# A change to a kernel

A Trainium2 kernel in raw Bass. Each change is traced through the code before it is run; then its result is given, and at the end why.

## The inputs

From the reference program:

~~~python
D_MODEL = 1024
BATCH = 1
SEQ = 512
DEPTH = 1
CHUNK = 64
HEAD_DIM = 64
A_HEADS = 4
IDX_HEADS = 4
IDX_DIM = 64
TOPK_MAX = 256
A_QBLOCK = 64
B_HEADS = 4
B_PREV_CHUNKS = 8
B_REL_PAST = 256
B_REL_FUTURE = CHUNK - 1
B_REL_SIZE = B_REL_PAST + B_REL_FUTURE + 1
C_HEADS = 4
C_KV_HEADS = 2
WINDOW = 128
C_PREV_CHUNKS = WINDOW // CHUNK - 1
D_HEADS = 4
SB_QBLOCK = 128
T5_BUCKETS = 32
T5_MAX_DIST = 128
T5_HEADS = A_HEADS + C_HEADS
N_BRANCH = 4
BRANCH_WIDTH = 4 * HEAD_DIM
D_FF = -(-(8 * D_MODEL) // (3 * 256)) * 256
ALPHA = (2 * DEPTH) ** 0.25
BETA = (8 * DEPTH) ** -0.25
LN_EPS = 1e-5
NEG_INF = -1e30
IN_WIDTH = sum(IN_SIZES)
kernel_name = 'hybrid_chunk_streaming_block'
_drawn_inputs = setup_inputs
def setup_inputs(seed: int = 0) -> dict:
    key = jax.random.key(seed)
    ks = jax.random.split(key, 14)
    def nrm(k, shape, scale):
        return jax.random.normal(k, shape, jnp.float32) * scale
    return {
        'x': nrm(ks[0], (BATCH, SEQ, D_MODEL), 1.0),
        'w_in': nrm(ks[1], (DEPTH, D_MODEL, IN_WIDTH), D_MODEL ** -0.5),
        'rel_bias_b': nrm(ks[2], (DEPTH, B_REL_SIZE, B_HEADS), 0.5),
        'sinks_c': nrm(ks[3], (DEPTH, C_HEADS), 1.0),
        'w_branch': nrm(ks[4], (DEPTH, N_BRANCH, BRANCH_WIDTH, D_MODEL), BETA * BRANCH_WIDTH ** -0.5),
        'w_out': nrm(ks[5], (DEPTH, D_MODEL, D_MODEL), BETA * D_MODEL ** -0.5),
        'ln_mix_g': 1.0 + nrm(ks[6], (DEPTH, D_MODEL), 0.02),
        'ln_mix_b': nrm(ks[7], (DEPTH, D_MODEL), 0.02),
        'w_ffn_in': nrm(ks[8], (DEPTH, D_MODEL, 2 * D_FF), D_MODEL ** -0.5),
        'w_ffn_out': nrm(ks[9], (DEPTH, D_FF, D_MODEL), BETA * D_FF ** -0.5),
        'ln_ffn_g': 1.0 + nrm(ks[10], (DEPTH, D_MODEL), 0.02),
        'ln_ffn_b': nrm(ks[11], (DEPTH, D_MODEL), 0.02),
        't5_table': nrm(ks[12], (T5_BUCKETS, T5_HEADS), 0.5),
    }
def setup_inputs(seed=0):
    import zlib
    import numpy as np
    out = dict(_drawn_inputs(seed))
    spreads = {}
    factors = {'rel_bias_b': 5.977,
     'sinks_c': 22.656,
     'ln_mix_b': 2.751,
     'ln_ffn_g': 8.556,
     'ln_ffn_b': 8.278,
     't5_table': 3.354}
    for name, (base, spread) in spreads.items():
        noise = np.random.default_rng([zlib.crc32(name.encode()), seed]).standard_normal(out[name].shape)
        drawn = base * np.exp(spread * noise) if base else spread * noise
        out[name] = jnp.asarray(drawn.astype(out[name].dtype))
    for name, factor in factors.items():
        out[name] = (out[name] * factor).astype(out[name].dtype)
    return out
~~~

## The kernel

This version passes the check below. Parts that the changes do not touch are left out, as marked.

~~~python
from contextlib import ExitStack
import concourse.bass as bass
from concourse import mybir
SEQ, D_MODEL = 512, 1024
P = 128
HEAD = 64
HEADS = 4
D_FF = 2816
ALPHA = 2.0 ** 0.25
LN_EPS = 1e-5
TOPK = 128
NEG = -1e30
TAKEN = -3e38
SCALE = HEAD ** -0.5
# ... lines 15 to 17 left out
CHUNK_LEN = 64
KT = D_MODEL // P
TOK = SEQ // P
CHUNK_COLS = 2048
CW = CHUNK_COLS // KT
FT = D_FF // P
PAIRS = D_FF // CW
# ... lines 25 to 32 stand in the diff
    SLOTS += [("G", (_b, j)) for j in range(4)] + [("W", _b)]
SLOTS[-2], SLOTS[-1] = SLOTS[-1], SLOTS[-2]
EARLY = 6
N_SLOTS = len(SLOTS)
PIECES = [(0, 1), (1, 2)] + [(k, k + 2) for k in range(2, KT, 2)]
OUT0 = N_SLOTS
# ... lines 39 to 50 stand in the diff
def score_place(kind, r):
    if kind == "C":
        return [(0, 0, 0, 128), (0, 128, 0, 256), (1, 0, 128, 256), (1, 256, 256, 256)][r]
    return [(1, 384, 0, 128), (2, 0, 0, 256), (1, 0, 0, 384), (0, 0, 0, 512)][r]
# ... lines 55 to 58 left out
def bank_width(kind, b):
    return ([512, 384] if kind == "C" else [512, 512, 256])[b]
# ... lines 61 to 74 left out
def score_banks_before(n):
    return sum(banks_of(k) for k, _, _ in UNITS[:n])
def stage2_banks_before(n):
    return sum(banks_of(k) for k, _, _ in UNITS[:n] if k != "I")
def soft_before(n):
    return sum(k in "ABC" for k, _, _ in UNITS[:n])
def d_before(n):
    return sum(k == "D" for k, _, _ in UNITS[:n])
def pv_before(n):
    return sum(k != "I" for k, _, _ in UNITS[:n])
# ... lines 85 to 88 left out
for _c in range(N_SLOTS):
    if SLOTS[_c] == ("W", BRANCH_ORDER[-1]):
        EMPTIED_BY += ["dve"] * EARLY + ["act"] * (8 - EARLY)
    else:
# ... lines 93 to 98 stand in the diff
    f32, f32r, bf16 = mybir.dt.float32, mybir.dt.float32r, mybir.dt.bfloat16
    ACT, ALU, AX = mybir.ActivationFunctionType, mybir.AluOpType, mybir.AxisListType
    K = 1024
    base = -(-nc.sbuf_base // 32) * 32
    def at(name, offset, shape, dt):
        return nc.alloc_sbuf_tensor_at(name, shape, dt, offset=base + int(offset))
# ... lines 105 to 109 left out
    R = 80 * K
# ... lines 111 to 116 left out
    bias = {"A": at("bias_a", R + 53 * K, [P, HEADS, 512], f32),
            "B": at("bias_b", R + 61 * K, [P, HEADS, 512], f32),
            "C": at("bias_c", R + 69 * K, [P, HEADS, 256], f32)}
    probs = at("probs", R + 73 * K, [P, 1280], f32)
    probsT = at("probsT", R + 78 * K, [P, 1280], f32)
    pT_hi = at("pT_hi", R + 78 * K, [P, 1280], f32r)
    pT_lo, v_odd, o_sum = {}, {}, {}
    for kinds, first, summed in (("D", R + 88 * K, R + 95 * K), ("B", R + 28 * K, R + 46 * K), ("CA", R + 61 * K, R + 46 * K)):
        for kind in kinds:
# ... lines 126 to 147 left out
    M = R + 120 * K
    ident = at("ident", M, [P, P], f32)
    ident_bf = at("ident_bf", M + 512, [P, P], bf16)
    not_causal = at("not_causal", M + 768, [P, P], bf16)
    small = M + 1024
    v_even = at("v_stack_0", small + 24 * 32, [P, TOK, P], f32r)
    top = small + 24 * 32 + 2048
    places = {}
    for kinds, even_first, odd in (("ID", R + 36 * K, R + 98 * K), ("B", R + 36 * K, R + 22 * K),
# ... lines 157 to 164 stand in the diff
    sink_bc = tiny("sink_bc", 0, [P, HEADS])
    row_max = tiny("row_max", 1, [P, TOK])
    neg_max = tiny("neg_max", 2, [P, TOK])
    row_sum = tiny("row_sum", 3, [P, TOK])
    row_inv = tiny("row_inv", 4, [P, TOK])
    sink_exp = tiny("sink_exp", 5, [P, TOK])
# ... lines 171 to 182 left out
    VL = SEQ + P
    vec_dram = nc.dram_tensor("bias_vectors", (3 * HEADS, VL), f32, kind="Internal").ap()
    ctx = ExitStack()
    with ctx:
        banks = [ctx.enter_context(nc.psum_tensor(f"bank{i}", [P, 512], f32)) for i in range(8)]
        prod, score, obank = banks[0:4], banks[4:7], banks[7]
        def sem(name):
            return ctx.enter_context(nc.semaphore(name))
# ... lines 191 to 193 left out
        x_loaded = [sem(f"x_loaded{i}") for i in range(len(PIECES))]
        sink_loaded, resid_loaded = sem("sink_loaded"), sem("resid_loaded")
        ln1_loaded, ln2_loaded, cols_loaded = sem("ln1_loaded"), sem("ln2_loaded"), sem("cols_loaded")
        tables_loaded, vec_stored, bias_loaded = sem("tables_loaded"), sem("vec_stored"), sem("bias_loaded")
        stored = sem("stored")
        pool_step, consts_ready, bias_ready = sem("pool_step"), sem("consts_ready"), sem("bias_ready")
        x_hi_ready, x_lo_ready = sem("x_hi_ready"), sem("x_lo_ready")
        hi_ready, lo_ready = sem("hi_ready"), sem("lo_ready")
        out_chunk_done, ffn_chunk_done, merged = sem("out_chunk_done"), sem("ffn_chunk_done"), sem("merged")
        tile_done, act_emptied, dve_emptied = sem("tile_done"), sem("act_emptied"), sem("dve_emptied")
# ... lines 204 to 210 stand in the diff
        o_part_ready, o_sum_ready = sem("o_part_ready"), sem("o_sum_ready")
        act_step, dve_step = sem("act_step"), sem("dve_step")
        y_hi_ready, y_lo_ready = sem("y_hi_ready"), sem("y_lo_ready")
        mix_done, mean_ready, squares_ready = sem("mix_done"), sem("mean_ready"), sem("squares_ready")
        var_ready, root_ready = sem("var_ready"), sem("root_ready")
        rstd_ready, norm_ready = sem("rstd_ready"), sem("norm_ready")
        turned, x1t_ready = sem("turned"), sem("x1t_ready")
        x1_hi_ready, x1_lo_ready, x1_scaled = sem("x1_hi_ready"), sem("x1_lo_ready"), sem("x1_scaled")
        gate_done, up_done = sem("gate_done"), sem("up_done")
        tanh_ready, gated, hidden_ready, h_hi_ready, h_lo_ready = (
            sem("tanh_ready"), sem("gated"), sem("hidden_ready"), sem("h_hi_ready"), sem("h_lo_ready"))
        ffn_done, out_ready, norm_half_ready = sem("ffn_done"), sem("out_ready"), sem("norm_half_ready")
        block = ctx.enter_context(nc.Block())
        def head_rows(kind, h):
# ... lines 225 to 227 left out
            if kind == "I":
                return t[:, h // 2], t[:, 2], HEAD * (h % 2)
            return t[:, h // 2], t[:, 2 + h // 2], HEAD * (h % 2)
# ... lines 231 to 236 stand in the diff
        def value_stack(n):
            return v_odd[UNITS[n][0]] if n % 2 else v_even
        def bias_keys(kind, h, width):
            return bias[kind][:, h, 0:width][:, ::-1]
# ... lines 241 to 279 left out
        def _(pool):
            steps = [0]
            def step(ins):
                steps[0] += 1
                ins.then_inc(pool_step, 1)
            def step_wait():
                pool.wait_ge(pool_step, steps[0])
# ... lines 287 to 319 left out
            for tile, row, width in ((bias["B"], 2 * HEADS, 512), (bias["C"], HEADS, 256), (bias["A"], 0, 512)):
                first = vec_dram.offset + row * VL + 1
# ... lines 322 to 348 left out
        def _(act):
            steps = [0]
            def step(ins):
                steps[0] += 1
                ins.then_inc(act_step, 1)
            def step_wait():
                act.wait_ge(act_step, steps[0])
# ... lines 356 to 361 left out
            def empty_tile(c, j):
# ... lines 363 to 366 left out
                if kind == "G":
                    branch, quarter = what
# ... lines 369 to 379 left out
                elif kind == "N":
                    width = CVW if what == "cvw" else 256
# ... lines 382 to 384 left out
                else:
                    dst = {"iq": ("I", j), "aq": ("A", j), "ak": ("A", 2 + j), "bq": ("B", j), "bk": ("B", 2 + j),
                           "dq": ("D", j), "dk": ("D", 2 + j), "cq": ("C", j),
                           "ikck": (("I", 2), ("C", 2))[j]}[what]
                    ins = act.activation(qk[dst[0]][:, dst[1], :], src[:], ACT.Copy)
                ins.then_inc(act_emptied, 1)
# ... lines 391 to 443 stand in the diff
                    act.wait_ge(stage2_done, stage2_banks_before(n) + b + 1)
# ... lines 445 to 451 stand in the diff
                    act.wait_ge(bias_ready, 1)
                act.wait_ge(pv_done, pv_before(n) + 1)
                if pv_before(n):
# ... lines 455 to 461 stand in the diff
                act.wait_ge(o_sum_ready, pv_before(n) + 1)
                act.activation(o_hi[rows, O_BUF[kind], h // 2, :], o_sum[kind][rows, :], ACT.Copy).then_inc(o_hi_ready, 1)
            def value_high(n):
                kind, h, _ = UNITS[n]
                what = "cvw" if kind == "C" else kind.lower() + "v"
                act.wait_ge(act_emptied, emptied_before("act", TILE0[slot_of(what) + 1]))
                if pv_before(n) >= 2:
                    act.wait_ge(pv_done, pv_before(n) - 1)
                act.activation(value_stack(n)[:, :, 0:HEAD], value_head(kind, h), ACT.Copy).then_inc(v_hi_ready, 1)
            def stack_high(n):
                if n is None:
                    return
                kind, h, _ = UNITS[n]
                q, k, _ = head_rows(kind, h)
                rows, others = stack_rows(kind, h)
                q_stack, k_stack, _ = places[kind, n % 2]
                need = {"I": "ikck", "D": "dk", "B": "bk", "C": "cq", "A": "ak"}[kind]
# ... lines 479 to 489 stand in the diff
                act.wait_ge(first_loaded[i], 16)
                act.activation(w_hi[:, 0, s], raw[:, 0, s], ACT.Copy).then_inc(first_hi_ready, 1)
                act.wait_ge(x_loaded[i], 16)
# ... lines 493 to 515 stand in the diff
                elif SLOTS[t][0] != "W" and t < N_SLOTS - 1:
                    empty_tile(t, 1)
# ... lines 518 to 526 left out
            def square(n, tok):
# ... lines 528 to 530 left out
                act.activation(deviation[:, tok % 2, :], resid[:, tok, :], ACT.Square, bias=neg_mean[:, tok:tok + 1],
                               accum_out=squares[:, tok:tok + 1]).then_inc(squares_ready, 1)
# ... lines 533 to 570 left out
        def _(dve):
            steps = [0]
            def step(ins):
                steps[0] += 1
                ins.then_inc(dve_step, 1)
            def step_wait():
                dve.wait_ge(dve_step, steps[0])
            def low(c, s=None):
                s = c % 2 if s is None else s
                dve.wait_ge(hi_ready, c)
                dve.tensor_tensor(w_lo[:, s, :], raw[:, s, :], w_hi[:, s, :].bitcast(f32), ALU.subtract).then_inc(lo_ready, 1)
# ... lines 582 to 588 left out
            def late_gate(d):
# ... lines 590 to 594 left out
                dve.tensor_tensor(y[:, d, :], y[:, d, :], gates[:, d, :], ALU.add).then_inc(merged, 1)
            def y_low(k):
                dve.wait_ge(y_hi_ready, k + 1)
                dve.scalar_tensor_tensor(y_lo[:, k, :], y[:, k, :], 0.5, y_hi[:, k, :].bitcast(f32), ALU.mult,
                                         ALU.subtract).then_inc(y_lo_ready, 1)
            def stack_low(n):
                if n is None:
                    return
                kind, h, _ = UNITS[n]
# ... lines 604 to 613 stand in the diff
                for b, r in enumerate((3, 2, 1)):
                    _, col, _, width = score_place("I", r)
                    s = slice(b * 512 + col, b * 512 + col + width)
                    weight = va["C"][:, r, 2 * HEAD + h:2 * HEAD + h + 1]
                    dve.wait_ge(relu_ready, 3 * h + b + 1)
                    if h == 0:
                        ins = dve.tensor_scalar(sel[:, s], probs[:, s], weight, None, ALU.mult)
                    else:
                        dve.wait_ge(index_used, 3 * (h - 1) + b + 1)
                        ins = dve.scalar_tensor_tensor(sel[:, s], probs[:, s], weight, sel[:, s], ALU.mult, ALU.add)
                    ins.then_inc(index_used, 1)
                if h == HEADS - 1:
                    dve.wait_ge(index_used, 3 * HEADS)
                    for b, r in enumerate((3, 2, 1)):
                        end = b * 512 + P * (r + 1)
                        last = dve.memset(sel[0:CHUNK_LEN, end - CHUNK_LEN:end], NEG)
                    step(last)
                    step_wait()
            def search(first, count):
                for i in range(first, first + count):
                    r = 3 - i % 3
                    b, col, _, width = score_place("I", r)
                    s = slice(b * 512 + col, b * 512 + col + width)
                    step(dve.max(top8[:], sel[:, s]))
                    step_wait()
# ... lines 639 to 652 stand in the diff
                dve.wait_ge(o_hi_ready, pv_before(n) + 1)
                dve.tensor_tensor(o_lo[rows, O_BUF[kind], h // 2, :], o_sum[kind][rows, :],
                                  o_hi[rows, O_BUF[kind], h // 2, :].bitcast(f32), ALU.subtract).then_inc(o_lo_ready, 1)
            def probs_low(n):
                kind, h, _ = UNITS[n]
                for b in range(banks_of(kind)):
                    s = slice(b * 512, b * 512 + bank_width(kind, b))
                    dve.wait_ge(pT_hi_ready, stage2_banks_before(n) + b + 1)
                    dve.tensor_tensor(pT_lo[kind][:, s], score[b][:, 0:bank_width(kind, b)], pT_hi[:, s].bitcast(f32),
                                      ALU.subtract).then_inc(probsT_ready, 1)
            def value_low(n):
                kind, h, _ = UNITS[n]
                dve.wait_ge(v_hi_ready, pv_before(n) + 1)
                v = value_stack(n)
                dve.tensor_tensor(v[:, :, HEAD:P], value_head(kind, h), v[:, :, 0:HEAD].bitcast(f32),
                                  ALU.subtract).then_inc(v_lo_ready, 1)
            def mask_unit(n):
                dve.wait_ge(bias_ready, 1)
                dve.wait_ge(stage2_done, stage2_banks_before(n))
                for r in (3, 2, 1):
                    b, col, _, width = score_place("A", r)
                    s = slice(b * 512 + col, b * 512 + col + width)
# ... lines 675 to 681 stand in the diff
                if kind == "C":
                    dve.wait_ge(sink_loaded, 16)
                for r in ((0, 1, 2, 3) if kind == "C" else (3, 2, 0, 1)):
                    b, col, _, width = score_place(kind, r)
# ... lines 686 to 688 left out
                    dve.wait_ge(scores_done, first + b + 1)
                    last = dve.tensor_tensor_reduce(out=probs[:, s], in0=score[b][:, col:col + width], in1=added, scale=SCALE,
                                                    scalar=start, op0=ALU.add, op1=ALU.max, accum_out=row_max[:, r:r + 1])
# ... lines 692 to 701 stand in the diff
                    step_wait()
                step(dve.reciprocal(row_inv[:], row_sum[:]))
                step_wait()
                for r in (3, 2, 0, 1):
                    b, col, _, width = score_place(kind, r)
# ... lines 707 to 729 stand in the diff
                dve.wait_ge(first_hi_ready, i + 1)
                dve.tensor_tensor(w_lo[:, 0, s], raw[:, 0, s], w_hi[:, 0, s].bitcast(f32), ALU.subtract).then_inc(first_lo_ready, 1)
                dve.wait_ge(x_hi_ready, i + 1)
                dve.tensor_tensor(x_lo[:, k:end, :], xraw[:, k:end, :], x_hi[:, k:end, :].bitcast(f32),
# ... lines 734 to 773 stand in the diff
                if branch is not None:
                    for d in range(4, EARLY if last_branch else 8):
                        gate_product(branch, t, d)
                        if last_branch:
# ... lines 778 to 786 stand in the diff
                    step(last)
                    step_wait()
# ... lines 789 to 795 left out
            def row_means(done, tok):
                for half in range(2):
                    dve.wait_ge(done, 2 * tok + half + 1)
                    v = resid[:, tok, 512 * half:512 * (half + 1)]
                    step(dve.scalar_tensor_tensor(v, v, ALPHA, banks[2 * tok + half][:], ALU.mult, ALU.add,
                                                  accum_out=sums[:, half, tok:tok + 1]))
# ... lines 802 to 804 left out
            def refine(n, tok):
# ... lines 806 to 811 left out
                ins = dve.tensor_tensor(rstd[:, one], rstd[:, one], newton[:, one], ALU.mult)
# ... lines 813 to 892 left out
        def _(pe):
# ... lines 894 to 922 left out
            def slot_half(t, half, between=None):
# ... lines 924 to 937 left out
                if kind == "N":
                    width = CVW if what == "cvw" else 256
# ... lines 940 to 944 left out
                else:
                    ins = products(prod[g % 4][:], columns(s, P * half, P, CW), x_all, range(KT), between)
                ins.then_inc(tile_done, 1)
            def unit_scores(n):
# ... lines 949 to 956 stand in the diff
                    pe.wait_ge(consts_ready, 1)
                order = {"I": ((3,), (2,), (1,)), "C": ((0, 1), (2, 3))}.get(kind, ((3,), (2, 0), (1,)))
                for tiles in order:
                    for r in tiles:
                        b, col, k0, width = score_place(kind, r)
# ... lines 962 to 970 left out
            def unit_stage2(n):
                kind, h, _ = UNITS[n]
                order = ((0, 1), (2, 3)) if kind == "C" else ((0,), (1, 3), (2,))
                if kind == "D":
                    pe.wait_ge(stick_ready, d_before(n) + 1)
                else:
                    pe.wait_ge(probs_ready, soft_before(n) + 1)
                for bank_keys in order:
                    for kb in bank_keys:
                        b, col, q0, width = key_place(kind, kb)
                        for r in range(q0 // P, (q0 + width) // P):
                            pb, pcol, k0, _ = score_place(kind, r)
                            p0 = pb * 512 + pcol + P * kb - k0
                            c0 = col + P * r - q0
                            ins = pe.transpose(score[b][:, c0:c0 + P], probs[:, p0:p0 + P], ident[:])
                    ins.then_inc(stage2_done, 1)
            def unit_values(n):
# ... lines 988 to 993 left out
                for kb in range(TOK):
                    b, col, q0, width = key_place(kind, kb)
# ... lines 996 to 999 left out
                ins.then_inc(pv_done, 1)
            pe.wait_ge(warm_ready, 1)
            for _ in range(WARM_UP):
                pe.matmul(obank[:], warm[:, 0:P], warm[:], start=True, stop=True)
# ... lines 1004 to 1019 stand in the diff
                    return pe.matmul(banks[2 * tok + half][:], left[a][:, k, P * tok:P * (tok + 1)],
                                     (w_hi, w_lo)[b][:, (c0 + j) % 2, first:first + 512], start=k == 0 and n == 0,
# ... lines 1022 to 1086 left out
def _chunk(w, rows, cols):
    part = w[rows, cols]
# ... lines 1089 to 1102 left out
    for c, (kind, what) in enumerate(SLOTS):
# ... lines 1104 to 1142 left out
~~~

## The check

Each version is built for the chip and then run in the instruction-level simulator with its race detector on. The run must end, and the outputs must be finite and agree with the reference within bounds. A version can fail by a data race, a semaphore race, a deadlock, NaN or inf, wrong values, a read of memory that it has not written, or a refusal by the build. The simulator fills memory that was never written with NaN and refuses most reads of bytes that still belong to an earlier tile. The race detector takes semaphore waits and drains, with what follows from them, as order. Queue order serves between TensorE's matmuls and transposes, except in the row-tile case below; on another engine it does not order a compute instruction's write after an earlier compute instruction's read, whatever the distance. It also counts as data races, when nothing orders them, two engines on one PSUM bank and 32-partition quadrant, reads included; two matmuls from different row tiles of one tiling mode into one bank and quadrant; and two Pool instructions in which different Q7 cores both read or both write the same 16 partitions, the cores being counted from each operand's start partition. A wait on an engine's compute instruction covers its earlier compute instructions. Most reads of SBUF or PSUM bytes last written under another tensor's name are refused, padding included.

## Change 1, to the kernel above

~~~diff
--- before.py
+++ after.py
@@ -25,8 +25,8 @@
 AQ, AK, AV, IQ, IK, IW, BQ, BK, BV, CQ, CK, CV, DQ, DK, DV, GATES = (
     0, 256, 512, 768, 1024, 1088, 1092, 1348, 1604, 1860, 2116, 2244, 2372, 2628, 2884, 3140)
 CVW = 2 * HEAD + HEADS
-PROJECT = [("T", "iq"), ("T", "ikck"), ("N", "cvw"), ("T", "aq"), ("T", "ak"), ("N", "av"),
-           ("T", "dq"), ("T", "dk"), ("N", "dv"), ("T", "bq"), ("T", "bk"), ("N", "bv"), ("T", "cq")]
+PROJECT = [("T", "iq"), ("T", "ikck"), ("N", "cvw"), ("T", "dq"), ("T", "dk"), ("N", "dv"),
+           ("T", "aq"), ("T", "ak"), ("N", "av"), ("T", "bq"), ("T", "bk"), ("N", "bv"), ("T", "cq")]
 BRANCH_ORDER = ["D", "B", "C", "A"]
 SLOTS = list(PROJECT)
 for _b in BRANCH_ORDER:
@@ -39,12 +39,15 @@
 FIN0 = OUT0 + 4
 FOUT0 = FIN0 + 2 * PAIRS
 N_CHUNKS = FOUT0 + FT // 2
-UNITS = ([("I", h, 3 + h) for h in range(4)] + [("D", h, 9 + h) for h in range(4)]
-         + [("B", h, 13 + h) for h in range(4)] + [("C", h, 18 + h) for h in range(4)]
-         + [("A", h, 23 + h) for h in range(4)])
-UNIT_AT = {s: n for n, (_, _, s) in enumerate(UNITS)}
-ROUNDS = {7: 8, 8: 8, 9: 2, 10: 2, 11: 2, 12: 2, 13: 4, 14: 3, 15: 3, 16: 3, 18: 4, 19: 4, 20: 3}
+INDEX_SLOT = 3
+UNITS = ([("I", h, INDEX_SLOT + h // 2) for h in range(4)] + [("D", h, 6 + 2 * h) for h in range(4)]
+         + [("B", h, 13 + h) for h in range(4)] + [("C", h, 18 + i) for i, h in enumerate((0, 2, 1, 3))]
+         + [("A", h, s) for h, s in enumerate((24, 25, 26, 29))])
+UNIT_AT = {s: n for n, (kind, _, s) in enumerate(UNITS) if kind != "I"}
+ROUNDS = {5: 6, 6: 1, 7: 5, 8: 1, 9: 5, 10: 1, 11: 5, 12: 1, 13: 2, 14: 2, 15: 2, 16: 2, 17: 2, 18: 3, 19: 3, 20: 3, 21: 3,
+          22: 1}
 assert sum(ROUNDS.values()) == 3 * (TOPK // 8)
+MASK_SLOT = 22
 O_BUF = {"D": 0, "B": 1, "C": 0, "A": 1}
 def banks_of(kind):
     return 2 if kind == "C" else 3
@@ -93,6 +96,9 @@
         EMPTIED_BY += ["dve" if SLOTS[_c][0] == "W" else "act"] * tiles_of(_c)
 def emptied_before(engine, g):
     return EMPTIED_BY[:g].count(engine)
+def late(t):
+    n = UNIT_AT.get(t - 1)
+    return n is not None and UNITS[n][0] == "D" and t not in UNIT_AT
 def slot_of(what):
     return next(i for i, (_, w) in enumerate(SLOTS) if w == what)
 def layer_program(nc, stream, xT, x, t5T, relR, sinks, g1c, b1c, g1, b1, g2, b2, out):
@@ -157,8 +163,11 @@
                                    ("CA", R + 8 * K, R + 10 * K)):
         for kind in kinds:
             for parity, where in enumerate(((even_first, top, top + 2 * K), (odd, odd + 2 * K, odd + 4 * K))):
+                if kind == "I":
+                    where = (where[0], R + 42 * K, R + 44 * K)
                 places[kind, parity] = [at(f"{name}_{kind}{parity}", w, [P, SEQ], f32r)
                                         for name, w in zip(("q_stack", "k_stack", "k_low"), where)]
+    places["I", 1][1:] = places["I", 0][1:]
     warm = at("warm", top, [P, SEQ], bf16)
     def tiny(name, i, shape):
         return at(name, small + 32 * i, shape, f32)
@@ -204,7 +213,7 @@
         scores_done, stage2_done, pv_done = sem("scores_done"), sem("stage2_done"), sem("pv_done")
         relu_ready, index_used = sem("relu_ready"), sem("index_used")
         logits_ready, exp_ready, probs_ready = sem("logits_ready"), sem("exp_ready"), sem("probs_ready")
-        soft_ready, log_ready, stick_ready = sem("soft_ready"), sem("log_ready"), sem("stick_ready")
+        abs_ready, soft_ready, log_ready, stick_ready = sem("abs_ready"), sem("soft_ready"), sem("log_ready"), sem("stick_ready")
         stack_hi_ready, stack_lo_ready, warm_ready = sem("stack_hi_ready"), sem("stack_lo_ready"), sem("warm_ready")
         probsT_ready, o_hi_ready, o_lo_ready = sem("probsT_ready"), sem("o_hi_ready"), sem("o_lo_ready")
         pT_hi_ready, v_hi_ready, v_lo_ready = sem("pT_hi_ready"), sem("v_hi_ready"), sem("v_lo_ready")
@@ -231,6 +240,8 @@
         def stack_rows(kind, h):
             row = head_rows(kind, h)[2]
             return slice(row, row + HEAD), slice(HEAD - row, 2 * HEAD - row)
+        def new_keys(kind, h):
+            return {"I": h == 0, "C": h % 2 == 0}.get(kind, True)
         def value_head(kind, h):
             first = HEAD * (h // 2 if kind == "C" else h)
             return va[kind][:, :, first:first + HEAD]
@@ -391,53 +402,46 @@
             def y_high(k):
                 act.wait_ge(merged, 8 * (len(BRANCH_ORDER) - 2) + k + 1)
                 act.activation(y_hi[:, k, :], y[:, k, :], ACT.Copy, scale=0.5).then_inc(y_hi_ready, 1)
-            def unit_stage1(n, before):
-                kind, h, _ = UNITS[n]
-                first = score_banks_before(n)
-                if kind == "I":
-                    for b, r in enumerate((3, 2, 1)):
-                        act.wait_ge(scores_done, first + b + 1)
-                        if h:
-                            act.wait_ge(index_used, 3 * (h - 1) + b + 1)
-                        _, col, _, width = score_place("I", r)
-                        act.activation(probs[:, b * 512 + col:b * 512 + col + width], score[b][:, col:col + width],
-                                       ACT.Relu, scale=SCALE * 0.5).then_inc(relu_ready, 1)
-                elif kind == "D":
-                    d = d_before(n)
-                    if d:
-                        act.wait_ge(pv_done, pv_before(n))
-                    for b in range(3):
-                        w = bank_width("D", b)
-                        s = slice(b * 512, b * 512 + w)
-                        act.wait_ge(scores_done, first + b + 1)
-                        act.activation(probs[:, s], score[b][:, 0:w], ACT.Relu, scale=SCALE)
-                        step(act.activation(probsT[:, s], score[b][:, 0:w], ACT.Abs, scale=SCALE))
-                    unit_out(before)
-                    step_wait()
-                    for b in range(3):
-                        s = slice(b * 512, b * 512 + bank_width("D", b))
-                        step(act.activation(probsT[:, s], probsT[:, s], ACT.Exp, scale=-1.0))
-                    unit_out_high(before)
-                    for b in range(3):
-                        s = slice(b * 512, b * 512 + bank_width("D", b))
-                        step_wait()
-                        act.activation(probsT[:, s], probsT[:, s], ACT.Ln, bias=1.0).then_inc(soft_ready, 1)
-                    for b in range(3):
-                        s = slice(b * 512, b * 512 + bank_width("D", b))
-                        act.wait_ge(log_ready, 3 * d + b + 1)
-                        last = act.activation(probs[:, s], probs[:, s], ACT.Exp)
-                    last.then_inc(stick_ready, 1)
-                else:
-                    unit_out(before)
-                    act.wait_ge(logits_ready, soft_before(n) + 1)
-                    for r in (3, 2, 0, 1):
-                        b, col, _, width = score_place(kind, r)
-                        s = slice(b * 512 + col, b * 512 + col + width)
-                        last = act.activation(probs[:, s], probs[:, s], ACT.Exp, bias=neg_max[:, r:r + 1],
-                                              accum_out=row_sum[:, r:r + 1])
-                    if kind == "C":
-                        last = act.activation(sink_exp[:], neg_max[:], ACT.Exp, bias=sink_bc[:, h:h + 1])
-                    last.then_inc(exp_ready, 1)
+            def index_relu(n):
+                h = UNITS[n][1]
+                for b, r in enumerate((3, 2, 1)):
+                    act.wait_ge(scores_done, score_banks_before(n) + b + 1)
+                    if h:
+                        act.wait_ge(index_used, 3 * (h - 1) + b + 1)
+                    _, col, _, width = score_place("I", r)
+                    act.activation(probs[:, b * 512 + col:b * 512 + col + width], score[b][:, col:col + width],
+                                   ACT.Relu, scale=SCALE * 0.5).then_inc(relu_ready, 1)
+            def stick_log(n):
+                act.wait_ge(pv_done, pv_before(n))
+                for b in range(3):
+                    w = bank_width("D", b)
+                    act.wait_ge(scores_done, score_banks_before(n) + b + 1)
+                    act.activation(probsT[:, b * 512:b * 512 + w], score[b][:, 0:w], ACT.Abs, scale=SCALE).then_inc(abs_ready, 1)
+                for b in range(3):
+                    s = slice(b * 512, b * 512 + bank_width("D", b))
+                    act.wait_ge(abs_ready, 3 * d_before(n) + b + 1)
+                    step(act.activation(probsT[:, s], probsT[:, s], ACT.Exp, scale=-1.0))
+                for b in range(3):
+                    s = slice(b * 512, b * 512 + bank_width("D", b))
+                    act.wait_ge(act_step, steps[0] - 2 + b)
+                    act.activation(probsT[:, s], probsT[:, s], ACT.Ln, bias=1.0).then_inc(soft_ready, 1)
+            def stick_weights(n):
+                for b in range(3):
+                    s = slice(b * 512, b * 512 + bank_width("D", b))
+                    act.wait_ge(log_ready, 3 * d_before(n) + b + 1)
+                    last = act.activation(probs[:, s], probs[:, s], ACT.Exp)
+                last.then_inc(stick_ready, 1)
+            def softmax_exp(n):
+                kind, h, _ = UNITS[n]
+                act.wait_ge(logits_ready, soft_before(n) + 1)
+                for r in (3, 2, 0, 1):
+                    b, col, _, width = score_place(kind, r)
+                    s = slice(b * 512 + col, b * 512 + col + width)
+                    last = act.activation(probs[:, s], probs[:, s], ACT.Exp, bias=neg_max[:, r:r + 1],
+                                          accum_out=row_sum[:, r:r + 1])
+                if kind == "C":
+                    last = act.activation(sink_exp[:], neg_max[:], ACT.Exp, bias=sink_bc[:, h:h + 1])
+                last.then_inc(exp_ready, 1)
             def unit_stage2(n):
                 kind, h, _ = UNITS[n]
                 for b in range(banks_of(kind)):
@@ -445,7 +449,7 @@
                     w = bank_width(kind, b)
                     act.activation(pT_hi[:, b * 512:b * 512 + w], score[b][:, 0:w], ACT.Copy).then_inc(pT_hi_ready, 1)
             def unit_out(n):
-                if n is None or UNITS[n][0] == "I":
+                if n is None:
                     return
                 kind, h, _ = UNITS[n]
                 if pv_before(n) == 0:
@@ -455,7 +459,7 @@
                     act.wait_ge(o_lo_ready, pv_before(n))
                 act.activation(o_sum[kind][0:HEAD, :], obank[HEAD:P, :], ACT.Copy).then_inc(o_part_ready, 1)
             def unit_out_high(n):
-                if n is None or UNITS[n][0] == "I":
+                if n is None:
                     return
                 kind, h, _ = UNITS[n]
                 rows = slice(HEAD * (h % 2), HEAD * (h % 2 + 1))
@@ -479,11 +483,14 @@
                 act.wait_ge(act_emptied, emptied_before("act", TILE0[slot_of(need) + 1]))
                 if n > 1:
                     act.wait_ge(scores_done, score_banks_before(n - 1))
-                if n:
-                    act.wait_ge(stack_lo_ready, n)
-                act.activation(q_stack[rows, :], q[rows, :], ACT.Copy)
-                act.activation(k_stack[rows, :], k[rows, :], ACT.Copy)
-                act.activation(k_stack[others, :], k[rows, :], ACT.Copy).then_inc(stack_hi_ready, 1)
+                    act.wait_ge(stack_lo_ready, n - 1)
+                last = act.activation(q_stack[rows, :], q[rows, :], ACT.Copy)
+                if new_keys(kind, h) and kind == "I":
+                    last = act.activation(k_stack[:], k[:], ACT.Copy)
+                elif new_keys(kind, h):
+                    act.activation(k_stack[rows, :], k[rows, :], ACT.Copy)
+                    last = act.activation(k_stack[others, :], k[rows, :], ACT.Copy)
+                last.then_inc(stack_hi_ready, 1)
             act.preload_act_table_set("natural_log_exp_and_others")
             for i, (k, end) in enumerate(PIECES):
                 s = slice(CW * k, CW * end)
@@ -493,23 +500,41 @@
                 act.activation(x_hi[:, k:end, :], xraw[:, k:end, :], ACT.Copy).then_inc(x_hi_ready, 1)
             for t in range(N_SLOTS):
                 before, now = UNIT_AT.get(t - 1), UNIT_AT.get(t)
-                if before is not None and UNITS[before][0] != "I":
+                kind = UNITS[now][0] if now is not None else None
+                if before is not None and not late(t):
                     unit_stage2(before)
                 high(t + 1)
                 if t == N_SLOTS - 1:
                     for k in range(EARLY):
                         y_high(k)
+                if t in (INDEX_SLOT, INDEX_SLOT + 1):
+                    first = 2 * (t - INDEX_SLOT)
+                    for j in range(2):
+                        index_relu(first + j)
+                        if t == INDEX_SLOT:
+                            stack_high(j + 2)
+                        empty_tile(t, j)
+                    continue
+                if kind == "D":
+                    value_high(now)
+                    stick_log(now)
                 stack_high(UNIT_AT.get(t + 1))
-                if now is not None:
-                    if UNITS[now][0] != "I":
-                        value_high(now)
-                    unit_stage1(now, before)
-                else:
-                    unit_out(before)
-                if now is None or UNITS[now][0] != "D":
-                    unit_out_high(before)
-                if SLOTS[t][0] != "W":
+                if late(t):
                     empty_tile(t, 0)
+                    unit_stage2(before)
+                unit_out(before)
+                if kind is not None and kind != "D":
+                    softmax_exp(now)
+                unit_out_high(before)
+                if kind is not None and kind != "D":
+                    value_high(now)
+                if t == INDEX_SLOT - 1:
+                    stack_high(0)
+                    stack_high(1)
+                if SLOTS[t][0] != "W" and not late(t):
+                    empty_tile(t, 0)
+                if kind == "D":
+                    stick_weights(now)
                 if SLOTS[t] == ("W", BRANCH_ORDER[-1]):
                     for j in range(EARLY, 8):
                         empty_tile(t, j)
@@ -604,10 +629,15 @@
                 q, k, _ = head_rows(kind, h)
                 rows, others = stack_rows(kind, h)
                 q_stack, k_stack, k_low = places[kind, n % 2]
+                if kind != "I" and (n < HEADS + 2 or n % 2 and UNITS[n - 2][0] != kind and kind != "A"):
+                    dve.wait_ge(scores_done, score_banks_before(n - 1))
+                    dve.memset(k_low[others, :].bitcast(f32), 0.0)
                 dve.wait_ge(stack_hi_ready, n + 1)
-                dve.tensor_tensor(q_stack[others, :], q[rows, :], q_stack[rows, :].bitcast(f32), ALU.subtract)
-                dve.tensor_tensor(k_low[rows, :], k[rows, :], k_stack[rows, :].bitcast(f32), ALU.subtract)
-                dve.tensor_tensor(k_low[others, :], k[rows, :], k_stack[rows, :].bitcast(f32), ALU.subtract).then_inc(stack_lo_ready, 1)
+                last = dve.tensor_tensor(q_stack[others, :], q[rows, :], q_stack[rows, :].bitcast(f32), ALU.subtract)
+                if new_keys(kind, h):
+                    part = slice(0, P) if kind == "I" else rows
+                    last = dve.tensor_tensor(k_low[part, :], k[part, :], k_stack[part, :].bitcast(f32), ALU.subtract)
+                last.then_inc(stack_lo_ready, 1)
             def index_unit(n):
                 h = UNITS[n][1]
                 dve.wait_ge(act_emptied, emptied_before("act", TILE0[slot_of("cvw") + 1]))
@@ -639,14 +669,14 @@
                     step(dve.match_replace(sel[:, s], top8[:], sel[:, s], TAKEN))
                     step_wait()
             def unit_out(n):
-                if n is None or UNITS[n][0] == "I":
+                if n is None:
                     return
                 kind, h, _ = UNITS[n]
                 rows = slice(HEAD * (h % 2), HEAD * (h % 2 + 1))
                 dve.wait_ge(o_part_ready, pv_before(n) + 1)
                 dve.tensor_tensor(o_sum[kind][rows, :], obank[0:HEAD, :], o_sum[kind][0:HEAD, :], ALU.add).then_inc(o_sum_ready, 1)
             def unit_out_low(n):
-                if n is None or UNITS[n][0] == "I":
+                if n is None:
                     return
                 kind, h, _ = UNITS[n]
                 rows = slice(HEAD * (h % 2), HEAD * (h % 2 + 1))
@@ -675,7 +705,7 @@
                     last = dve.tensor_tensor(probs[:, s], bias_keys("A", UNITS[n][1], width), sel[:, s], ALU.add)
                 step(last)
                 step_wait()
-            def softmax_unit(n, before, first_round, rounds):
+            def softmax_unit(n, before, t):
                 kind, h, _ = UNITS[n]
                 first, m = score_banks_before(n), soft_before(n)
                 dve.wait_ge(bias_ready, 1)
@@ -692,10 +722,9 @@
                 step(last)
                 step_wait()
                 dve.tensor_scalar(neg_max[:], row_max[:], -1.0, None, ALU.mult).then_inc(logits_ready, 1)
+                stack_low(UNIT_AT.get(t + 1))
                 unit_out(before)
-                stack_low(n + 1 if UNIT_AT.get(UNITS[n][2] + 1) else None)
-                unit_out_low(before)
-                search(first_round, rounds)
+                low(t + 1)
                 dve.wait_ge(exp_ready, m + 1)
                 if kind == "C":
                     step(dve.tensor_tensor(row_sum[:], row_sum[:], sink_exp[:], ALU.add))
@@ -707,23 +736,28 @@
                     s = slice(b * 512 + col, b * 512 + col + width)
                     last = dve.tensor_scalar(probs[:, s], probs[:, s], row_inv[:, r:r + 1], None, ALU.mult)
                 last.then_inc(probs_ready, 1)
-            def stick_unit(n, before):
-                d = d_before(n)
-                unit_out(before)
-                stack_low(n + 1)
-                for r in (3, 2, 0, 1):
-                    b, col, _, width = score_place("D", r)
-                    s = slice(b * 512 + col, b * 512 + col + width)
-                    dve.wait_ge(soft_ready, 3 * d + b + 1)
-                    step(dve.tensor_tensor_scan(probsT[:, s][:, ::-1], probs[:, s][:, ::-1], probsT[:, s][:, ::-1], 0.0,
-                                                ALU.add, ALU.add))
-                step_wait()
+            def stick_relu(n):
+                if d_before(n) == 0:
+                    dve.wait_ge(index_used, 3 * HEADS)
                 for b in range(3):
                     w = bank_width("D", b)
-                    s = slice(b * 512, b * 512 + w)
-                    dve.scalar_tensor_tensor(probs[:, s], score[b][:, 0:w], SCALE, probsT[:, s], ALU.mult,
+                    dve.wait_ge(abs_ready, 3 * d_before(n) + b + 1)
+                    step(dve.tensor_scalar(probs[:, b * 512:b * 512 + w], score[b][:, 0:w], SCALE, 0.0, ALU.mult, ALU.max))
+                step_wait()
+            def stick_scan(n):
+                d = d_before(n)
+                for b, tiles in enumerate(((3,), (2, 0), (1,))):
+                    w = bank_width("D", b)
+                    whole = slice(b * 512, b * 512 + w)
+                    dve.wait_ge(soft_ready, 3 * d + b + 1)
+                    for r in tiles:
+                        _, col, _, width = score_place("D", r)
+                        s = slice(b * 512 + col, b * 512 + col + width)
+                        step(dve.tensor_tensor_scan(probsT[:, s][:, ::-1], probs[:, s][:, ::-1], probsT[:, s][:, ::-1], 0.0,
+                                                    ALU.add, ALU.add))
+                    step_wait()
+                    dve.scalar_tensor_tensor(probs[:, whole], score[b][:, 0:w], SCALE, probsT[:, whole], ALU.mult,
                                              ALU.subtract).then_inc(log_ready, 1)
-                unit_out_low(before)
             dve.memset(warm[:], 0.0).then_inc(warm_ready, 1)
             for i, (k, end) in enumerate(PIECES):
                 s = slice(CW * k, CW * end)
@@ -734,40 +768,50 @@
                                   ALU.subtract).then_inc(x_lo_ready, 1)
             for t in range(N_SLOTS):
                 before, now = UNIT_AT.get(t - 1), UNIT_AT.get(t)
-                if before is not None and UNITS[before][0] != "I":
+                kind = UNITS[now][0] if now is not None else None
+                branch = BRANCH_ORDER.index(SLOTS[t][1]) if SLOTS[t][0] == "W" else None
+                last_branch = branch == len(BRANCH_ORDER) - 1
+                rounds = ROUNDS.get(t, 0)
+                first_round = sum(n for slot, n in ROUNDS.items() if slot < t)
+                if before is not None and not late(t):
                     probs_low(before)
-                if now is not None and UNITS[now][0] == "A":
-                    mask_unit(now)
-                branch = BRANCH_ORDER.index(SLOTS[t][1]) if SLOTS[t][0] == "W" else None
-                if branch is None:
-                    low(t + 1)
-                last_branch = branch == len(BRANCH_ORDER) - 1
                 if branch is not None:
                     dve.wait_ge(act_emptied, emptied_before("act", TILE0[t]))
                     for d in range(4):
                         gate_product(branch, t, d)
                         if last_branch and d:
                             add_branch(branch, d - 1)
+                if kind is None or kind == "D":
                     low(t + 1)
-                rounds = ROUNDS.get(t, 0)
-                first_round = sum(n for slot, n in ROUNDS.items() if slot < t)
-                kind = UNITS[now][0] if now is not None else None
-                if kind == "I":
-                    index_unit(now)
-                if kind is None or kind == "I":
+                if t in (INDEX_SLOT, INDEX_SLOT + 1):
+                    for j in range(2):
+                        index_unit(2 * (t - INDEX_SLOT) + j)
+                        if t == INDEX_SLOT:
+                            stack_low(j + 2)
+                elif t == INDEX_SLOT - 1:
+                    stack_low(0)
+                    stack_low(1)
+                elif kind is None:
                     stack_low(UNIT_AT.get(t + 1))
+                    if late(t):
+                        search(first_round, 2)
+                        first_round, rounds = first_round + 2, rounds - 2
+                        probs_low(before)
+                    unit_out(before)
+                    unit_out_low(before)
                 elif kind == "D":
-                    stick_unit(now, before)
-                if kind is not None and kind != "I":
+                    stick_relu(now)
                     value_low(now)
-                if kind is not None and kind in "ABC":
-                    softmax_unit(now, before, first_round, rounds)
+                    stick_scan(now)
+                    stack_low(UNIT_AT.get(t + 1))
                 else:
-                    if kind is None:
-                        unit_out(before)
-                        unit_out_low(before)
-                    if branch is None:
-                        search(first_round, rounds)
+                    if kind == "A":
+                        mask_unit(now)
+                    softmax_unit(now, before, t)
+                    unit_out_low(before)
+                    value_low(now)
+                if branch is None:
+                    search(first_round, rounds)
                 if t and SLOTS[t - 1][0] == "W" and 0 < BRANCH_ORDER.index(SLOTS[t - 1][1]) < len(BRANCH_ORDER) - 1:
                     for d in range(8):
                         add_branch(BRANCH_ORDER.index(SLOTS[t - 1][1]), d)
@@ -778,9 +822,8 @@
                             add_branch(branch, d - 1)
                     if last_branch:
                         add_branch(branch, EARLY - 1)
-                    if kind is None:
-                        search(first_round, rounds)
-                if t == max(ROUNDS) + 2:
+                    search(first_round, rounds)
+                if t == MASK_SLOT:
                     for b, r in enumerate((3, 2, 1)):
                         s = slice(b * 512, b * 512 + P * (r + 1))
                         last = dve.tensor_scalar(sel[:, s], sel[:, s], TAKEN / 2, NEG * UNSCALE, ALU.is_gt, ALU.mult)
@@ -949,8 +992,8 @@
                 kind, h, _ = UNITS[n]
                 q_stack, k_stack, k_low = places[kind, n % 2]
                 pe.wait_ge(stack_lo_ready, n + 1)
-                if n and UNITS[n - 1][0] == "I":
-                    pe.wait_ge(relu_ready, 3 * (UNITS[n - 1][1] + 1))
+                if n and n <= HEADS:
+                    pe.wait_ge(relu_ready, 3 * n)
                 elif n:
                     pe.wait_ge(probsT_ready, stage2_banks_before(n))
                 if kind == "D":
@@ -1004,16 +1047,24 @@
             first_chunk()
             for t in range(1, N_SLOTS):
                 before, now = UNIT_AT.get(t - 1), UNIT_AT.get(t)
-                if before is not None and UNITS[before][0] != "I":
+                if before is not None and not late(t):
                     unit_stage2(before)
                 pe.wait_ge(lo_ready, t)
                 def units():
                     if now is not None:
                         unit_scores(now)
-                    if before is not None and UNITS[before][0] != "I":
+                    if before is not None:
                         unit_values(before)
-                slot_half(t, 0, units)
-                slot_half(t, 1)
+                if t in (INDEX_SLOT, INDEX_SLOT + 1):
+                    for half in range(2):
+                        slot_half(t, half, lambda: unit_scores(2 * (t - INDEX_SLOT) + half))
+                elif late(t):
+                    slot_half(t, 0)
+                    unit_stage2(before)
+                    slot_half(t, 1, units)
+                else:
+                    slot_half(t, 0, units)
+                    slot_half(t, 1)
             def rows_product(c0, n_chunks, left, chunk_signal, done, left_ready, first_banks_free):
                 def tile(j, tok, kk, n, half):
                     (a, b), k, first = PARTS[n], 2 * j + kk, D_MODEL * kk + 512 * half
~~~

### Trace

1. The diff, in its order.
- `PROJECT`: the D slots move to 3-5, the A slots to 6-8.
- `UNITS`, `UNIT_AT`, `ROUNDS`, `MASK_SLOT`: two index units per slot in slots 3 and 4. D sits at 6, 8, 10, 12; B at 13-16; C in head order 0, 2, 1, 3 at 18-21; A at 24, 25, 26, 29.
- `late(t)`: slots 7, 9, 11.
- `places`: I keys at R+42K and R+44K, shared by both parities.
- New semaphore `abs_ready`; new `new_keys`.
- ACT: `index_relu`, `stick_log`, `stick_weights`, `softmax_exp`; `stack_high` writes keys only when new.
- DVE: `stack_low` writes one half of `k_low` and a memset fills the other at times; `stick_relu` and `stick_scan` are new; `softmax_unit` is reordered.
- PE: the `relu_ready` wait changes, with two index units per slot and late stage 2.

2. Search rounds. 6+1+5+1+5+1+5+1 = 25, then five twos = 10, four threes = 12, and 1: total 48 = 3 * 16. Late slots 7, 9 and 11 carry 5 rounds each, so splitting 2 and 3 loses none. Slot 22 is the W slot of C: its search runs inside the branch block, and then `t == MASK_SLOT` builds the mask. A starts at 24. The order holds.

3. Does slot 3 deadlock? At t=2 ACT runs `stack_high(0)` and `stack_high(1)`, and DVE the two `stack_low`, giving `stack_lo_ready` = 2. PE at slot 3 half 0 scores unit 0, so `scores_done` = 3. ACT `index_relu(0)` gives `relu_ready` = 3, then `stack_high(2)` waits for `scores_done` 3 and `stack_lo_ready` 1, both reached. PE half 1 needs `3 * n` = 3 for unit 1. Unit 3 needs 9, unit 4 needs 12. ACT `index_relu(1)` waits for `index_used` 1, 2, 3 from `index_unit(0)`, which DVE runs before `stack_low(2)`. It needs cvw emptied, which ACT did at t=2. No cycle. The lambda is called inside the same `half` trip, so its captured `half` is right, provided the left-out body calls it at once.

4. Are shared I keys overwritten while in use? Only h=0 writes them; both parities name the same handles after `places["I", 1][1:] = places["I", 0][1:]`. `q_stack` alone changes for units 2 and 3, behind `scores_done` of units 0 and 1. `k_stack[:]` copies all 128 rows of the key tile. The other occupants of R+42K..46K are in left-out lines, so nothing can be said there.

5. D handshake, unit 4 (slot 6). `stick_log` issues Abs from score banks and then increments `abs_ready` to 1, 2, 3. DVE `stick_relu` reads each bank after that Abs, so ACT and DVE do not share the bank there. It writes `probs` after `index_used` 12, and for later D units behind `pv_done` through `abs_ready`. `step_wait()` closes the write before the scan. Exp waits for each Abs; Ln waits for `steps[0] - 2 + b`, the three Exps in turn. The scan waits for `soft_ready` 3d+b+1, then `step_wait`, then `log_ready`. `stick_weights` waits for `log_ready`. Each read is ordered.

6. Late slot 7. PE does half 0, then stage 2 of unit 4 on `stick_ready` 1. ACT at t=6 calls `stick_weights` before leaving the slot, so this is reachable. ACT empties tile 0 of slot 7 before copying transposes; DVE does two rounds and then `probs_low`. PE does values in half 1. No wait points backwards.

7. C reuse: n=12 (h=0) and n=14 (h=1) share parity 0, n=13 (h=2) and n=15 (h=3) parity 1. `new_keys` is true for h=0 and 2. The C branch of `head_rows` is left out; the grouping fits kv head h//2. No fault is shown.

8. `k_low` now. Formerly both halves were written by `tensor_tensor` for each unit. Now, for kinds other than I, only `part = rows` is written (when the keys are new), and the other half by `dve.memset(k_low[others, :].bitcast(f32), 0.0)` when `n < HEADS + 2 or n % 2 and UNITS[n - 2][0] != kind and kind != "A"`.
- n=4 (D, h=0, parity 0): memset rows 64..127 of `k_low_D0`; the wait `scores_done` on units 0-2 precedes it.
- n=5 (D, h=1): memset rows 0..63 of `k_low_D1`.
- n=6, 7: the halves keep their zeros under the same names, and the row parity agrees.
- n=8 (B, h=0, parity 0): 8 < 6 is false, 8 % 2 is 0. No memset.
- n=9: 9 % 2 is 1, `UNITS[7]` is D, so there is a memset.
- n=12 and n=16: even, no memset. n=17: excluded by `kind != "A"`.

9. Who wrote rows 64..127 of `k_low` for n=8? `places` allocates by `at(f"{name}_{kind}{parity}", ...)`. The even `k_low` is at `top + 2 * K` for D, B, C and A, but under four names: `k_low_D0`, `k_low_B0`, `k_low_C0`, `k_low_A0`. Only I is rebound to shared handles. For n=8 DVE writes `k_low_B0` rows 0..63 only. Rows 64..127 hold zeros last written at n=4 as `k_low_D0`. The numbers are right, but the name is not.

10. Does PE read those rows? The matmul lines of `unit_scores` are left out. `q_stack` carries high in `rows` and low in `others`, and the former code filled both halves of `k_low`; the memset exists to make the second half harmless in a 128-row product. The read covers all 128 partitions. It comes after `stack_lo_ready` 9, so order is fine, but the first read of `k_low_B0` rows 64..127 meets bytes last written as `k_low_D0`. The check refuses such a read. n=12 (`k_low_C0`), n=16 (`k_low_A0`) and n=17 (`k_low_A1`) repeat it.

11. Could anything write `k_low_B0` earlier? The printed writers of `k_low` are `stack_low` alone, and n=8 is the first unit of B on parity 0. Nothing fills it.

12. Weighing. Rounds, handshakes and slot order close on printed lines. The unwritten half of `k_low_B0` is met on every schedule, at slot 13. The forecast is a refused read there, with the values otherwise correct. What remains open is the left-out matmul operand and regions.

Verdict before the run: it reads memory that it has not written, or goes out of bounds (chance of passing: 13 in 100).

### Result

The version read memory that it had not written, or went out of bounds.

~~~text
RuntimeError: Attempt to read data for sbuf tensor k_low_B0_119 (id: 76) accessed memory that's potentially conflicting with
  - k_low_D0_113 (line 110, 
~~~

## Why change 1 failed

Another version passed the same check. Against the failing version:

~~~diff
--- before.py
+++ after.py
@@ -158,15 +158,17 @@
     small = M + 1024
     v_even = at("v_stack_0", small + 24 * 32, [P, TOK, P], f32r)
     top = small + 24 * 32 + 2048
-    places = {}
+    places, stacks = {}, {}
     for kinds, even_first, odd in (("ID", R + 36 * K, R + 98 * K), ("B", R + 36 * K, R + 22 * K),
                                    ("CA", R + 8 * K, R + 10 * K)):
         for kind in kinds:
             for parity, where in enumerate(((even_first, top, top + 2 * K), (odd, odd + 2 * K, odd + 4 * K))):
                 if kind == "I":
                     where = (where[0], R + 42 * K, R + 44 * K)
-                places[kind, parity] = [at(f"{name}_{kind}{parity}", w, [P, SEQ], f32r)
-                                        for name, w in zip(("q_stack", "k_stack", "k_low"), where)]
+                for name, w in zip(("q_stack", "k_stack", "k_low"), where):
+                    if (name, w) not in stacks:
+                        stacks[name, w] = at(f"{name}_{kind}{parity}", w, [P, SEQ], f32r)
+                places[kind, parity] = [stacks[name, w] for name, w in zip(("q_stack", "k_stack", "k_low"), where)]
     places["I", 1][1:] = places["I", 0][1:]
     warm = at("warm", top, [P, SEQ], bf16)
     def tiny(name, i, shape):
~~~

For kinds other than I, `stack_low` now writes only `part = rows` of `k_low`; the other half depends on a memset. For unit 8 (B, h=0, slot 13), `n < HEADS + 2` is 8 < 6 and `n % 2` is 0, so no memset runs. DVE writes `k_low_B0` rows 0..63. Rows 64..127 at the same address, `top + 2 * K`, were zeroed at unit 4 under the name `k_low_D0`; unit 6 rewrote only rows 0..63. The score matmul then reads `k_low_B0`, and the simulator names `k_low_D0` as the conflicting tensor. The matmul line is left out, but the message fits a read of both halves.

The deciding rule is the check's: most reads of bytes last written under another tensor's name are refused.

The repair keeps `stacks[name, w]`, one handle per name and offset, so D, B, C and A share the even `k_low`, and C and A share the odd one. It adds no write and moves no address. The zeros were already the intended contents, so it removes the naming conflict rather than a wrong byte. The passing simulator run shows that the values are right with those zeros. By the code's addresses a chip would read the same zeros, so only the checker objects; no chip run shows it.

The trace in hindsight. Steps 8 to 10 decided it, and the message names the same pair, `k_low_B0` and `k_low_D0`.

One step is false. Step 2 says "Slot 22 is the W slot of C": `PROJECT` fills slots 0-12, D takes 13-16 and W 17, B takes 18-21 and W 22, so slot 22 is the W slot of B. The search and the mask still run there, before A at 24.

Steps 3, 4, 7 and 10 rested partly on left-out lines. The result supports step 10's read of both halves. The passing version, which differs only in the handles, also settles the open doubts over slot order, handshakes, shared I keys and C reuse in the simulator. The later repeats at units 12, 16 and 17 were not run.

To carry over. When a change stops rewriting part of a buffer and relies on contents left by an earlier phase, check that both phases use the same tensor handle, not merely the same offset, and evaluate the memset condition at the first unit of each kind and parity.
